# A change to a kernel

A Trainium2 kernel in Tile for eight cores. Each change is traced through the code before it is run; then its result is given, and at the end why.

## The inputs

From the reference program:

~~~python
D_MODEL = 1024
BATCH = 1
SEQ = 1024
DEPTH = 1
DEC_BATCH = 1
DEC_SEQ = 256
PAST_LEN = 128
N_META = 16
ATTN_WIDTH = 512
HYENA_WIDTH = D_MODEL - ATTN_WIDTH
N_HEADS = 4
QK_NOPE = 128
QK_ROPE = 64
V_HEAD = ATTN_WIDTH // N_HEADS
Q_LORA = 256
KV_LORA = 128
ROPE_BASE = 10000.0
Q_BLOCK = 128
HYENA_ORDER = 2
SHORT_CONV = 3
FILTER_EMB = 33
FILTER_BANDS = (FILTER_EMB - 1) // 2
FILTER_HIDDEN = 64
N_FILTERS = HYENA_ORDER * 2 * HYENA_WIDTH
DECAY_TARGET = 1e-2
FAST_DECAY_PCT = 0.3
SLOW_DECAY_PCT = 1.5
D_FF = 4 * D_MODEL
NORM_EPS = 1e-6
IN_COLS = Q_LORA + KV_LORA + QK_ROPE + (HYENA_ORDER + 1) * HYENA_WIDTH
kernel_name = "hymba_mla_hyena_encoder"
~~~

The reference program's inputs, by name, type and shape, before any split over the cores:

~~~text
x_prompt: bfloat16 [1, 1024, 1024]
x_sample: bfloat16 [1, 256, 1024]
meta_tokens: bfloat16 [16, 1024]
pre_mix_g: bfloat16 [1, 1024]
w_in: bfloat16 [1, 1024, 1984]
q_norm_g: bfloat16 [1, 256]
w_uq: bfloat16 [1, 256, 768]
kv_norm_g: bfloat16 [1, 128]
w_ukv: bfloat16 [1, 128, 1024]
conv_w: bfloat16 [1, 3, 1536]
f_w1: bfloat16 [1, 33, 64]
f_b1: bfloat16 [1, 64]
f_freq: bfloat16 [1, 64]
f_w2: bfloat16 [1, 64, 64]
f_b2: bfloat16 [1, 64]
f_w3: bfloat16 [1, 64, 2048]
f_decay: bfloat16 [1, 2048]
hy_bias: bfloat16 [1, 2, 512]
attn_out_g: bfloat16 [1, 512]
hy_out_g: bfloat16 [1, 512]
w_o: bfloat16 [1, 1024, 1024]
post_mix_g: bfloat16 [1, 1024]
pre_mlp_g: bfloat16 [1, 1024]
w_ff1: bfloat16 [1, 1024, 4096]
w_ff2: bfloat16 [1, 4096, 1024]
post_mlp_g: bfloat16 [1, 1024]
~~~

## The kernel

This version passes the check below. Parts that the changes do not touch are left out, as marked.

~~~python
import numpy as np
from concourse import mybir
import concourse.bass as bass
from concourse.replica_groups import get_cc_xor_peer_info
F32, BF, F16 = mybir.dt.float32, mybir.dt.bfloat16, mybir.dt.float16
ACT = mybir.ActivationFunctionType
OP = mybir.AluOpType
AX = mybir.AxisListType
GROUP = [list(range(8))]
EPS = 1e-6
LP, LS = 1040, 272
TP, NTP, TS, NTS = 106, 5, 72, 2
WP, WS = TP * NTP, TS * NTS
HC = WP // 2
CU = WP + 2 + WS + 2
SOFF = WP + 2
SB_ = 1045
SIZES = {
    'wu': (3072, 0, 6),
    'hjs': (1024, 8, 8),
    'hjp': (1024, 8, 8),
    'xo1': (2048, 0, 0),
# ... lines 23 to 100 left out
    'kss': (512, 2, 7),
    'PT': (8192, 2, 7),
    'PTm': (1024, 2, 7),
    'sm': (160, 2, 7),
    'mxm': (16, 2, 7),
    'smeta': (256, 2, 7),
    'Pt0': (4160, 2, 7),
    'Pt1': (2080, 0, -1),
    'cx': (1024, 2, 7),
    'oS': (2560, 0, -1),
    'qas': (256, 2, 7),
    'qrs': (256, 2, 7),
    'Ps': (544, 2, 7),
    'PTs': (768, 2, 7),
    'cxs': (256, 2, 7),
    'sqo': (1280, 0, -1),
    'ro': (640, 2, 7),
    'mx': (2560, 2, 9),
# ... lines 119 to 140 left out
    'hbA': (1024, 9, 9),
    'hbB': (1024, 9, 9),
    'hbS': (512, 9, 9),
    'zgA': (2048, 11, 12),
    'zgB': (2048, 11, 12),
    'zgS': (1024, 11, 12),
    'oA': (1024, 11, 12),
    'oB': (1024, 11, 12),
    'oSm': (512, 11, 12),
    'gA': (8192, 10, 12),
    'gB': (8192, 10, 12),
    'gS': (4096, 10, 12),
    'dgc': (2304, 1, 6),
    'hid': (10240, 10, 11),
}
INSIDE = {'wqr': ('PT', 0), 'wukT': ('PT', 2048), 'qn': ('PT', 3072), 'qt': ('PT', 4352), 'Pt1': ('Pt0', 2080), 'oS': ('Pt0', 0), 'sqo': ('Pt0', 2560)}
def _plan():
    placed, offs = [], {}
    for nm, (n, a, b) in sorted(SIZES.items(), key=lambda kv: (-(kv[1][2] - kv[1][1] >= 6), -kv[1][0])):
        if nm in INSIDE:
            continue
        n = (n + 31) // 32 * 32
        cands = sorted([0] + [o + m for o, m, _, _ in placed])
        for o in cands:
            if all(o + n <= o2 or o2 + m2 <= o or b < a2 or b2 < a for o2, m2, a2, b2 in placed):
                break
        placed.append((o, n, a, b))
        offs[nm] = o
    for nm, (host, o) in INSIDE.items():
        offs[nm] = offs[host] + o
    return offs
def input_shard_spec():
    every = ("core_a", "core_b", "hbm")
    return {"x_prompt": (None, every, None), "x_sample": (None, every, None), "hy_bias": (None, None, every)}
def _dft(L, T, nt, rows):
    W, H = T * nt, L // 2
# ... lines 177 to 188 left out
    for m in (ci, si):
        m[H:] = 0
    out = np.zeros((6, rows, nt, W), np.float16)
    for q, m in enumerate((ce, se, co, so, ci, si)):
        out[q, :T] = m.reshape(nt, T, W).transpose(1, 0, 2)
    return out
def _feats(L, pos):
    t = np.clip(pos, 0, None) / (L - 1.0)
    w = 2.0 * np.pi * pos / L
    f = np.linspace(1e-4, 15, 16)[:, None]
    return np.concatenate([t[None], np.cos(f * w[None]), -np.sin(f * w[None])], 0)
def _tables():
# ... lines 201 to 205 left out
    for L, T, nt, o in ((LP, TP, NTP, 0), (LS, TS, NTS, 5)):
# ... lines 207 to 212 left out
    e64 = np.eye(64)
    fold = np.block([[e64, e64], [e64, -e64]])
    dup = np.block([[e64, e64], [e64, e64]])
    mats = np.concatenate([eye, -eye, fold, dup], 1).astype(np.float16)
    inv = 1.0 / (10000.0 ** (np.arange(0, 64, 2) / 64.0))
    rope = np.zeros((8, 128, 176), np.float32)
    for r in range(8):
        pos = np.concatenate([16 + 128 * r + np.arange(128), 16 + 32 * r + np.arange(32), np.arange(16)])
        ang = pos[None, :] * inv[:, None]
        c, s = np.cos(ang), np.sin(ang)
        rope[r] = np.concatenate([c, c, -s, s], 0)
    q = np.arange(128)
    pats = np.concatenate([(q[:, None] % m == q[None, :] % m) for m in (64, 32)], 1).astype(np.float32)
    return feats, tv, mats, rope, pats
ORDER = (
    "ks k0 hs hp u1 la wt u0 at ta u2 k1 mi u2 la la la hp la la u2 u2 u2 la u0 hp u0 u2 u0 at ta ta ta "
    "ta u1 hs hs hp hp ta at ta ta ta ta ta u0 ks at ta at at ta ta k0 k0 hp hp at hp ta ks ks ks ks hs "
    "ks hs hp hs hp hp hs hs u0 hs hp hp at at at h3 h0 h0 hs hs h0 h0 h0 hs hs h1 wt h2 k1 hs at at hs "
    "hs h1 at at at h1 h1 u1 h2 h2 h2 u1 k1 hp hp h2 hp h1 h3 h3 hp hp h3 h3 u1 hp at hp hp at u1 wt wt "
    "wt hs at hs hs hs at w3 at w3 mi mi mi "
).split()
def _span(a):
    (ps, pn), rest = a.ap[0], a.ap[1:]
    p0, f0 = divmod(a.offset, ps) if ps else (0, a.offset)
    lo = f0 + sum(min(0, st * (n - 1)) for st, n in rest)
    hi = f0 + sum(max(0, st * (n - 1)) for st, n in rest) + 1
    return p0, p0 + pn, lo, hi
class _Model:
    def __init__(self):
        self.clk = {"pe": 0.0, "act": 0.0, "dve": 0.0, "pool": 0.0}
        self.writes, self.reads, self.avail, self.slots = {}, {}, {}, {}
        self.last = 0.0
        self.owner = {}
    def slot(self, kind, n, name):
        self.owner[name] = {}
        q = self.slots.setdefault(kind, [])
        if len(q) >= n:
            self.avail[name] = self.released(q[-n])
        q.append(name)
    def released(self, name):
        return max([r[4] for r in self.reads.get(name, [])] + [w[4] for w in self.writes.get(name, [])] + [0.0])
    def free(self, kind, n):
        q = self.slots.get(kind, [])
        return self.released(q[-n]) if len(q) >= n else 0.0
    def land(self, a, t):
        self.writes.setdefault(a.name, []).append((*_span(a), t, "dma"))
    def psum_owner(self, eng, ins, t):
        for a in ins:
            if a.name in self.owner:
                for who, e in self.owner[a.name].items():
                    if who != eng:
                        t = max(t, e + 0.13)
        return t
    def run(self, eng, outs, ins, cost):
        t = self.clk[eng]
        for group, tables in ((ins, (self.writes,)), (outs, (self.writes, self.reads))):
            for a in group:
                p0, p1, lo, hi = _span(a)
                t = max(t, self.avail.get(a.name, 0.0))
                for table in tables:
                    for q0, q1, l2, h2, e, who in table.get(a.name, ()):
                        if q0 < p1 and p0 < q1 and l2 < hi and lo < h2:
                            t = max(t, e + (0.0 if who == eng == "pe" else 0.12 if who == eng else 0.15))
        if eng != "pe":
# ... lines 277 to 284 left out
        for a in outs:
            sp = _span(a)
            inside = lambda r: sp[0] <= r[0] and r[1] <= sp[1] and sp[2] <= r[2] and r[3] <= sp[3]
            for table in (self.writes, self.reads):
                table[a.name] = [r for r in table.get(a.name, ()) if not inside(r)]
            self.writes[a.name].append((*sp, end, eng))
        if eng != "pe":
            self.last = max(self.last, end)
        return end
class _Engine:
    MODELLED = {"matmul", "activation", "copy", "mul", "tensor_copy", "tensor_tensor", "tensor_scalar", "scalar_tensor_tensor", "tensor_reduce", "reciprocal", "memset"}
    def __init__(self, real, name, model):
        self.real, self.nm, self.model = real, name, model
    def __getattr__(self, op):
# ... lines 299 to 301 left out
        def call(*args, **kw):
            aps = [a for a in args if isinstance(a, bass.AP)]
            outs, ins = aps[:1], aps[1:]
            for k_, a in kw.items():
                if isinstance(a, bass.AP):
                    (outs if k_ in ("out", "accum_out") else ins).append(a)
# ... lines 308 to 315 left out
            elif self.nm == "act":
                cost = (0.05 if op in ("copy", "mul") else 0.16) + 0.00083 * cols + (0.09 if len(outs) > 1 else 0)
            else:
                wide = any(a.dtype == F32 for a in outs + ins if a.ap[1:] and int(np.prod([n for st, n in a.ap[1:]])) > 1)
                cost = (0.06 if cols > 4 else 0.12) + cols * (0.00105 if wide else 0.00053)
                if self.nm == "pool":
                    cost = 0.1 + cols * (0.0014 if op != "tensor_scalar" else 0.0037)
            self.model.run(self.nm, outs, ins, cost)
            return f(*args, **kw)
        return call
def kernel(tc, ins, outs):
    nc = tc.nc
    feats_np, tv_np, mats_np, rope_np, pats_np = _tables()
    d_dp = nc.inline_tensor(_dft(LP, TP, NTP, 112), name="dft_p")
    d_ds = nc.inline_tensor(np.ascontiguousarray(_dft(LS, TS, NTS, 80).transpose(1, 0, 2, 3)), name="dft_s")
    d_feats = nc.inline_tensor(feats_np, name="feats_c")
    d_tv = nc.inline_tensor(tv_np, name="tv_c")
    d_mats = nc.inline_tensor(mats_np, name="mats_c")
    d_rope = nc.inline_tensor(rope_np, name="rope_c")
    d_pats = nc.inline_tensor(pats_np, name="pats_c")
    sync = nc.sync
    model = _Model()
    act, dve, pool, pe = (_Engine(e, n_, model) for e, n_ in ((nc.scalar, "act"), (nc.vector, "dve"), (nc.gpsimd, "pool"), (nc.tensor, "pe")))
    def mm(out, lhsT, rhs, start=True, stop=True, skip=False):
        return pe.matmul(out, lhsT, rhs, start=start, stop=stop, skip_group_check=skip)
    from contextlib import ExitStack
    es = ExitStack()
    with es:
# ... lines 344 to 349 left out
        rl = es.enter_context(tc.sbuf_pool(name="rl", bufs=3))
        ps1 = es.enter_context(tc.psum_pool(name="ps1", bufs=4))
        ps2 = es.enter_context(tc.psum_pool(name="ps2", bufs=2))
        big = es.enter_context(tc.sbuf_pool(name="big", bufs=1))
        offs = _plan()
        made = {}
        def TL(shape, dt, name, first=True):
            if name in made:
                return made[name]
            n = (2 if dt != F32 else 4) * int(np.prod(shape[1:]))
            assert n <= SIZES[name][0], (name, n)
            made[name] = big.tile(shape, dt, name=name, tag=name, offset=offs[name])
            return made[name]
        pending = {}
        def bank():
            q = model.slots.get("b", [])
            if len(q) >= 4 and q[-4] in pending:
                pending[q[-4]]()
            t = ps1.tile([128, 512], F32, name="bk", tag="bk")
            model.slot("b", 4, t[:].name)
            return t
        def dbl():
            t = ps2.tile([128, 2, 512], F32, name="db", tag="db")
            model.slot("d", 2, t[:].name)
            return t
        SYNC_DEP = mybir.DependencyInfo(mybir.DependencyClass.Sync, mybir.DependencyReason.DATA)
        chain = []
        def after(inst, other):
            tc.add_manual_dep(inst.ins, other.ins.name, SYNC_DEP, reason="load order")
        def bulk(out, in_, gate=None):
            i_ = sync.dma_start(out=out, in_=in_)
            if len(chain) >= 3:
                after(i_, chain[-3])
            if gate is not None:
                after(i_, gate)
            chain.append(i_)
            return i_
        mats = cst.tile([128, 512], F16, name="mats")
        I16, NI16, FM, DUP = (mats[:, 128 * i:128 * (i + 1)] for i in range(4))
        ones = cst.tile([128, 512], BF, name="ones")
        dve.memset(ones[:], 1.0)
        epsT = cst.tile([128, 1], F32, name="epsT")
# ... lines 392 to 397 left out
        vecB = TL([11, 128], BF, name="vecB")
        vecC = TL([32, 128], BF, name="vecC")
        tv = TL([128, 21], F32, name="tv")
        ft = TL([33, 2, WP + WS], F16, name="ft")
# ... lines 402 to 408 left out
        vrow = {}
        def rows(q, tile_, base, lst):
            rowi = 0
            for nm, n in lst:
                q.dma_start(out=tile_[rowi:rowi + n, :], in_=ins[nm][0].rearrange("(k p) -> k p", p=128))
                vrow[nm] = base + rowi
                rowi += n
        sync.dma_start(out=xo1[:], in_=ins["x_prompt"][0, :, :])
        act.dma_start(out=mats[:], in_=d_mats[:, :])
        rows(act, vecA, 0, (("pre_mix_g", 8),))
        dve.memset(fw2[:], 0.0)
        sync.dma_start(out=xo2[0:32, :], in_=ins["x_sample"][0, :, :])
        sync.dma_start(out=xo2[32:48, :], in_=ins["meta_tokens"][:, :])
        def load_wc(hf):
            sync.dma_start(out=wc[:, hf:hf + 4, 0:448], in_=ins["w_in"][0, hf * 128:(hf + 4) * 128, 0:448].rearrange("(k p) c -> p k c", p=128))
        load_wc(0)
        pid = sync.partition_id()
        sync.dma_start(out=dcr[:], in_=ins["f_decay"][:, :].rearrange("k (q c) -> k q c", q=4)[:, :, bass.ds(pid * 64, 64)])
        def load_wu(g):
            sync.dma_start(out=wu[:, :, g, :],
                           in_=ins["w_in"][0, :, 448 + 512 * g:448 + 512 * (g + 1)].rearrange("(k p) c -> p k c", p=128)[:, :, bass.ds(pid * 64, 64)])
# ... lines 430 to 434 left out
        vrow["conv"], vrow["hyb"] = 11, 20
        def strips(gate):
            cw = ins["conv_w"][0].rearrange("j (g c) -> j g c", g=3)
            after(sync.dma_start(out=vecB[0:9, 0:64], in_=ins["conv_w"][0].rearrange("j (g c) -> (j g) c", g=3)[:, bass.ds(pid * 64, 64)]), gate)
            for j in range(3):
                sync.dma_start(out=vecB[3 * j:3 * j + 3, 64:128], in_=cw[2 - j, :, bass.ds(pid * 64, 64)])
            sync.dma_start(out=vecB[9:11, :].rearrange("o (r c) -> o r c", r=2), in_=ins["hy_bias"][0].unsqueeze(1).to_broadcast([2, 2, 64]))
            load_wu(0)
            for hf in (0, 64):
                sync.dma_start(out=fw3[hf:hf + 64, :, :],
                               in_=ins["f_w3"][0].rearrange("k (q c) -> k q c", q=4)[:, :, bass.ds(pid * 64, 64)])
            load_wu(1)
            sync.dma_start(out=rope[:], in_=d_rope[bass.ds(pid, 1), :, :].rearrange("a p c -> (a p) c"))
        def pool_loads():
            for i, nm in enumerate(("f_b1", "f_freq", "f_b2")):
                pool.dma_start(out=vecF[i:i + 1, :].rearrange("p (r c) -> p r c", r=2), in_=ins[nm][:, :].unsqueeze(1).to_broadcast([1, 2, 64]))
            pool.dma_start(out=ft[:], in_=d_feats[:, :, :])
        vrow["q_norm_g"], vrow["kv_norm_g"] = 8, 10
        vt = cst.tile([128, 64], F32, name="vt")
        vtF = cst.tile([128, 4], F32, name="vtF")
        def flip(dst, src, n):
            b_ = bank()
            mm(b_[:, 0:n], src[:, :], I16[0:n, 0:n])
            dve.tensor_copy(dst, b_[:, 0:n])
        def V(nm, i=0, n=1):
            return vt[:, vrow[nm] + i:vrow[nm] + i + n]
        def warm(n):
            b_ = bank()
            for _ in range(n):
                mm(b_[:, :], ones[:, 0:128], ones[:, :])
        def colnorm(dst, sq_parts, n, dim):
            b_ = bank()
            for i, sp in enumerate(sq_parts):
                mm(b_[:, 0:n], ones[:, 0:128], sp, start=i == 0, stop=i == len(sq_parts) - 1)
            ms = rot_ln.tile([128, 176], F32, name="lg")
            act.activation(ms[:, 0:n], b_[:, 0:n], ACT.Ln, scale=1.0 / dim, bias=epsT[:, 0:1])
            act.activation(dst, ms[:, 0:n], ACT.Exp, scale=-0.5)
        def rstd(dst, src, P, dim):
            ms = rot.tile([128, 1], F32, name="ms")
            act.activation(ms[0:P, :], src, ACT.Ln, scale=1.0 / dim, bias=epsT[0:P, 0:1])
            act.activation(dst, ms[0:P, :], ACT.Exp, scale=-0.5)
        def adv(gen, n=1):
            for _ in range(n):
                if next(gen, gen) is gen:
                    return False
            return True
        streams, names = [], {}
        flags = {}
        def busy(eng, d):
            pass
        kinds = {}
        def named(nm, gen):
            names[id(gen)] = nm
            return gen
        def uses(kind, gen):
            kinds[id(gen)] = kind
            return gen
        def run_streams():
            for o in ORDER:
                if o[0] == "w" and o[1:].isdigit():
                    warm(int(o[1:]))
                    continue
                g_ = next(g_ for g_ in streams if names[id(g_)] == o)
                next(g_, None)
            for g_ in list(streams):
                assert next(g_, None) is None, names[id(g_)]
        TABLES = "natural_log_exp_and_others"
        act.preload_act_table_set(TABLES)
        scr = cst.tile([128, 8, 8], BF, name="scr")
# ... lines 504 to 512 left out
        CF = WP + WS
        MAGIC = 12582912.0
        fpar = cst.tile([128, 3], F32, name="fpar")
# ... lines 516 to 524 left out
        def xnorm(xt, P):
            junk = rot.tile([128, 1024], BF, name="junk")
            ss = rot.tile([128, 1], F32, name="ss")
            act.activation(junk[0:P, :], xt[0:P, :], ACT.Square, accum_out=ss[0:P, :])
            rs = rot.tile([128, 1], F32, name="rs")
            rstd(rs[0:P, :], ss[0:P, :], P, 1024)
            return rs
        def xscale(xt, P, c0, rs):
            dg = rot.tile([128, 128], F16, name="dg")
            dve.tensor_scalar(dg[0:P, 0:P], I16[0:P, 0:P], rs[0:P, :], None, OP.mult)
            for kk in range(2):
                b = bank()
                for k in range(4):
                    mm(b[:, k * P:(k + 1) * P], xt[0:P, (kk * 4 + k) * 128:(kk * 4 + k + 1) * 128], dg[0:P, 0:P])
                i_ = dve.tensor_tensor(aown[:, kk * 4:kk * 4 + 4, c0:c0 + P], b[:, 0:4 * P].rearrange("p (k t) -> p k t", k=4),
                                       V("pre_mix_g", kk * 4, 4).unsqueeze(2).to_broadcast([128, 4, P]), OP.mult)
            return i_
# ... lines 542 to 552 left out
        def decay(dst, T, o, i):
            for ab in range(2):
                bias = tv[0:T, 14 + o + i:15 + o + i] if ab else 0.0
                act.activation(dst[:, i, ab, :], adc[0:T, :], ACT.Exp, scale=tv[0:T, 7 * ab + o + i:7 * ab + o + i + 1], bias=bias)
# ... lines 557 to 567 left out
        def wrap_in(pieces, bias):
            for pt, lo, n in pieces:
                act.activation(fy[:, lo:lo + n], pt, ACT.Identity, scale=fpar[:, 0:1], bias=bias)
        def wrap():
            dve.tensor_scalar(fr[:], fy[:], MAGIC, MAGIC, OP.add, OP.subtract)
            dve.tensor_tensor(fy[:], fy[:], fr[:], OP.subtract)
# ... lines 574 to 606 left out
        act.preload_act_table_set(TABLES)
        model.clk["act"] += 1.28
        sq1 = TL([128, 2, 160], BF, name="sq1")
        act.activation(sq1[:].rearrange("p m t -> p (m t)"), cq[:, 0:320], ACT.Square)
        cc.wait_inc(cc.sems[0], n1, acquire=[aTp])
        cc.wait_inc(cc.sems[1], n2, acquire=[aTs])
        model.land(aTp, 13.0)
        model.land(aTs, 14.6)
        rq = TL([128, 160], F32, name="rq")
        rk = TL([128, 176], F32, name="rk")
# ... lines 617 to 620 left out
        pats = cst.tile([128, 256], F32, name="pats")
        def latents():
            yield "at", 14.0
            flip(vt[:, 8:11], vecK, 3)
            flip(vt[:, 11:22], vecB, 11)
            colnorm(rk[:], [sq2[:]], 176, 128)
            for q in (2, 5, 8):
                dve.tensor_scalar(dgc[:, q, :], I16, V("conv", q), None, OP.mult)
            flags["dgc2"] = model.last + 0.13
            yield 0.1, ()
            dve.tensor_tensor(kvo[:, 1, :], ck[:, 176:352], rope[:], OP.mult)
            k_done = dve.scalar_tensor_tensor(kvo[:, 0, :], ck[:, 0:176], V("kv_norm_g"), rk[:], OP.mult, OP.mult)
            n3 = cc.remote_dma_broadcast_einops(kva[:], kvo[:, :, 0:160], remote_sem=cc.sems[2], repeat="R p a t -> S p R a t")
            loads(k_done)
            model.last = 0.0
            for i in (1, 2):
                decay(dcP, TP, 0, i)
                flags["decP%d" % i] = model.last + 0.13
            yield 0.1, ()
            colnorm(rq[:], [sq1[:, 0, :], sq1[:, 1, :]], 160, 256)
            for m in range(2):
                dve.scalar_tensor_tensor(cqn[:, m, :], cq[:, m * 160:(m + 1) * 160], V("q_norm_g", m), rq[:], OP.mult, OP.mult)
            for q in (0, 3, 6, 1, 4, 7):
                pool.tensor_scalar(dgc[:, q, :], I16, V("conv", q), None, OP.mult)
            for o_ in range(2):
                pool.tensor_scalar(dgb[:, o_, :], I16, V("hyb", o_), None, OP.mult)
            flags["dgc0"] = flags["dgc1"] = model.clk["pool"] + 0.13
            flags["cqn"] = model.clk["dve"] + 0.13
            model.last = 0.0
            for i in (3, 4):
                decay(dcP, TP, 0, i)
                flags["decP%d" % i] = model.last + 0.13
            yield 0.0, ()
            rows(pool, vecC, 22, (("attn_out_g", 4), ("hy_out_g", 4), ("post_mix_g", 8), ("pre_mlp_g", 8), ("post_mlp_g", 8)))
            pool.dma_start(out=pats[:], in_=d_pats[:, :])
            for i in range(2):
                decay(dcS, TS, 5, i)
            yield 0.0, (), "decS"
            yield "at", 19.0
            cc.wait_inc(cc.sems[2], n3, acquire=[kva[:]])
            model.land(kva[:], 19.0)
            ec.close()
            e2x.append(es.enter_context(ExitStack()))
            e2x.append(e2x[0].enter_context(cs))
            yield 0.0, (), "E1"
        e2x = []
        dp = TL([112, 6, NTP, WP], F16, name="dp")
        dsm = TL([80, 6, NTS, WS], F16, name="dsm")
        wq = TL([128, 2, 768], BF, name="wq")
        wkv = TL([128, 1024], BF, name="wkv")
        wo = TL([128, 8, 1024], BF, name="wo")
        for q in (0, 2):
            bulk(dp[:, q], d_dp[q])
        def loads(gate):
            bulk(wq[:], ins["w_uq"][0].rearrange("(k p) c -> p k c", p=128), gate=gate)
            bulk(wkv[:], ins["w_ukv"][0])
            for q in (1, 3):
                bulk(dp[:, q], d_dp[q])
            t_ = 18.5
            for tl_, d_ in ((dp[:, 0], 1.8), (dp[:, 2], 1.8), (wq[:], 3.0), (wkv[:], 0.8), (dp[:, 1], 1.8), (dp[:, 3], 1.8), (dsm[:], 0.9), (dp[:, 4], 1.8), (dp[:, 5], 1.8)):
                t_ += d_
                model.land(tl_, t_)
            bulk(dsm[:], d_ds[:, :, :, :])
            for q in (4, 5):
                bulk(dp[:, q], d_dp[q])
            for k in range(0, 8, 2):
                bulk(wo[:, k:k + 2, :], ins["w_o"][0, k * 128:(k + 2) * 128, :].rearrange("(k p) c -> p k c", p=128))
        w1 = [None] * 8
        def load_w1(k, gate=None):
            w1[k] = TL([128, 8, 512], BF, name="w1_%d" % k)
            for hf in (0, 4):
                bulk(w1[k][:, hf:hf + 4, :], ins["w_ff1"][0, hf * 128:(hf + 4) * 128, 512 * k:512 * (k + 1)].rearrange("(k p) c -> p k c", p=128), gate=gate)
        xA, xB = TL([128, 512], BF, name="xA"), TL([128, 512], BF, name="xB")
        xS = TL([128, 256], BF, name="xS")
        gmP, glP = TL([128, 512], BF, name="gmP"), TL([128, 512], BF, name="glP")
        gmS, glS = TL([128, 256], BF, name="gmS"), TL([128, 256], BF, name="glS")
        def late_rows():
            for j in range(2):
                for tl, nm in ((gmP, "post_mix_g"), (glP, "post_mlp_g")):
                    sync.dma_start(out=tl[64 * j:64 * (j + 1), :], in_=ins[nm][:, 512 * j:512 * (j + 1)].to_broadcast([64, 512]))
                for tl, r0 in ((xA, 0), (xB, 64)):
                    sync.dma_start(out=tl[64 * j:64 * (j + 1), :], in_=ins["x_prompt"][0, r0:r0 + 64, 512 * j:512 * (j + 1)])
            for j in range(4):
                for tl, nm in ((gmS, "post_mix_g"), (glS, "post_mlp_g")):
                    sync.dma_start(out=tl[32 * j:32 * (j + 1), :], in_=ins[nm][:, 256 * j:256 * (j + 1)].to_broadcast([32, 256]))
                sync.dma_start(out=xS[32 * j:32 * (j + 1), :], in_=ins["x_sample"][0, :, 256 * j:256 * (j + 1)])
        KP = TL([128, 2, 2, WP], F32, name="KP")
        KS = TL([128, 2, 2, WS], F32, name="KS")
        cbs = {}
        def taps(nm, dcs, T, nt, off, do, L, key):
            tap = TL([T, 2, nt, 256], F16, name=nm)
            for i in range(nt):
                if nt == 2 and i == 0:
                    yield "need", "decS"
                if nt > 2 and i > 0:
                    yield "need", "decP%d" % i
                pair = bank(), bank()
# ... lines 718 to 720 left out
                for ab in range(2):
                    dve.tensor_tensor(tap[:, ab, i, :], pair[ab][0:T, 0:256], dcs[:, i, ab], OP.mult)
                model.last = 0.0
                yield 0.2, ()
            eng = dve if nt > 2 else pool
            tq = tap[:].rearrange("p ab i (o d c) -> p ab i o d c", o=2, d=2)
            for o_ in range(2):
# ... lines 728 to 730 left out
            for ab in range(2):
                f_, g_ = tq[:, ab, :, :, 0, :], tq[:, ab, :, :, 1, :]
                eng.tensor_tensor(sd[:, 0, ab], f_, g_, OP.add)
                eng.tensor_tensor(sd[:, 1, ab], f_, g_, OP.subtract)
            fl = lambda a: a.rearrange("p i o c -> p (i o c)")
            for ty in range(2):
                eng.tensor_tensor(fl(cb[:, 2 * ty]), fl(sd[:, ty, 0]), fl(sd[:, ty, 1]), OP.add if ty == 0 else OP.subtract)
                eng.tensor_tensor(fl(cb[:, 2 * ty + 1]), fl(sd[:, ty, 0]), fl(sd[:, ty, 1]), OP.subtract if ty == 0 else OP.add)
            cbs[L] = cb
            yield 0.0, (("dve", 3.0),) if nt > 2 else (("pool", 4.0),), key
        def get(nch):
            return dbl()[:] if nch == 2 else bank()[:].unsqueeze(1)
        def spectra(o_, T, nt, W, D, K, L):
            yield "need", "cb%d" % L
            cb = cbs[L]
            nch = 2 if W > 512 else 1
            cw_ = W // nch
            for ri in range(2):
                t = get(nch)
                for c in range(nch):
# ... lines 751 to 759 left out
        def queries():
# ... lines 761 to 794 left out
            for c in range(2):
                b = bank()
                mm(b[:, 0:320], DUP, qt[:, 2 * c:2 * c + 2, :])
                act.copy(qr[:, 2 * c:2 * c + 2, :].rearrange("p h t -> p (h t)"), b[:, 0:320])
            yield 0.4, (("act", 1.0),), "q"
        U = TL([128, 3, CU], F16, name="U")
        Z = TL([128, 3, CU], F16, name="Z")
        pool.memset(Z[:, :, 0:1], 0.0)
        pool.memset(Z[:, :, CU - 1:CU], 0.0)
        def uproj(g):
            t = dbl()
# ... lines 806 to 826 left out
            dve.tensor_copy(Z[:, g, 1:1 + WP].rearrange("p (c w) -> p c w", c=2), t[:, :, 0:265])
            pool.memset(Z[64:128, g, 1:2], 0.0)
            yield 0.85, (("dve", 0.7),), "zp%d" % g
            b = bank()
            for j in range(3):
                mm(b[:, 0:WS], dgc[:, 3 * j + g, :], U[:, g, SOFF + j:SOFF + j + WS], start=j == 0, stop=j == 2)
            dve.tensor_copy(Z[:, g, SOFF + 1:SOFF + 1 + WS], b[:, 0:WS])
            pool.memset(Z[64:128, g, SOFF + 1:SOFF + 2], 0.0)
            yield 0.25, (("dve", 0.3),), "zs%d" % g
        def hyena(T, nt, W, D, K, base, sfx):
            zin = Z[:, 2, base:base + W]
            nch = 2 if W > 512 else 1
            cw_ = W // nch
            cv_ = lambda a: a.rearrange("p (c w) -> p c w", c=nch)
            yield "need", "z%s2" % sfx
            for o_ in range(2):
                gate = Z[:, o_, base:base + W]
                zf = TL([T, nt, 128], BF, name="zf" + sfx)
                t = get(nch)
                for i in range(nt):
                    mm(t[0:T, i // 4, (i % 4) * 128:(i % 4 + 1) * 128], zin[:, T * i:T * (i + 1)], FM)
                flat = lambda a: a[0:T].rearrange("p b w -> p (b w)")[:, 0:nt * 128].rearrange("p (i c) -> p i c", c=128)
                act.copy(zf[:], flat(t))
                yield 0.35 if nch == 2 else 0.15, (("act", 0.7 if nch == 2 else 0.3),)
                yield "need", "K%s%d" % (sfx, o_)
                pr = TL([128, 4, W], BF, name="pr" + sfx)
                if nch == 1:
                    both = bank()
                for ri in range(2):
                    t = get(nch) if nch == 2 else both[:, 256 * ri:256 * ri + 256].unsqueeze(1)
                    for c in range(nch):
                        for i in range(nt):
                            mm(t[0:64, c, 0:cw_], zf[:, i, 64 * ri:64 * ri + 64], D[0:T, ri, i, c * cw_:(c + 1) * cw_], start=i == 0, stop=i == nt - 1)
                            mm(t[64:128, c, 0:cw_], zf[:, i, 64 - 64 * ri:128 - 64 * ri], D[0:T, 2 + ri, i, c * cw_:(c + 1) * cw_], start=i == 0, stop=i == nt - 1)
                    for q, (xi, ki) in enumerate(((0, 0), (0, 1), (1, 1), (1, 0))):
                        if xi == ri:
                            dve.tensor_tensor(cv_(pr[:, q, :]), t[:, 0:nch, 0:cw_], cv_(K[:, o_, ki, :]), OP.mult)
                    busy("dve", 0.7 if nch == 2 else 0.3)
                    yield 1.4 if nch == 2 else 0.16, (("dve", 0.7 if nch == 2 else 0.3),) if ri else ()
                YT = TL([T, 2, nt, 128], BF, name="YT" + sfx)
                for ri in range(2):
                    t = get(nch)
                    for i in range(nt):
                        ov = t[0:T, i // 4, (i % 4) * 128:(i % 4 + 1) * 128]
                        mm(ov, pr[:, (0, 1)[ri], T * i:T * (i + 1)], I16, start=True, stop=False)
                        mm(ov, pr[:, (2, 3)[ri], T * i:T * (i + 1)], NI16 if ri == 0 else I16, start=False, stop=True)
                    (dve.tensor_copy if ri else act.copy)(YT[:, ri], flat(t))
                yield 1.4 if nch == 2 else 0.5, (("act", 1.2 if nch == 2 else 0.6),)
                t = get(nch)
                for c in range(nch):
                    sl = slice(c * cw_, (c + 1) * cw_)
                    for i in range(nt):
                        st, sp = i == 0, i == nt - 1
                        mm(t[0:64, c, 0:cw_], YT[:, 0, i, 0:64], D[0:T, 0, i, sl], start=st, stop=False)
                        mm(t[64:128, c, 0:cw_], YT[:, 0, i, 64:128], D[0:T, 4, i, sl], start=st, stop=False)
                    for i in range(nt):
                        st, sp = i == 0, i == nt - 1
                        mm(t[0:64, c, 0:cw_], YT[:, 1, i, 64:128], D[0:T, 5, i, sl], start=False, stop=sp)
                        mm(t[64:128, c, 0:cw_], YT[:, 1, i, 0:64], D[0:T, 1, i, sl], start=False, stop=sp)
                PQ = TL([128, W], BF, name="PQ" + sfx)
                act.copy(cv_(PQ[:]), t[:, 0:nch, 0:cw_])
                yield 2.8 if nch == 2 else 0.35, (("act", 0.7 if nch == 2 else 0.35),)
                yield "need", "z%s%d" % (sfx, o_)
                t = get(nch)
                for c in range(nch):
                    sl = slice(c * cw_, (c + 1) * cw_)
                    mm(t[:, c, 0:cw_], dgb[:, o_, :], zin[:, sl], start=True, stop=False)
                    mm(t[:, c, 0:cw_], FM, PQ[:, sl], start=False, stop=True)
                zo = TL([128, W], BF, name="zo%d" % o_ + sfx)
                if o_ == 0:
                    dve.tensor_tensor(cv_(zo[:]), t[:, 0:nch, 0:cw_], cv_(gate), OP.mult)
                else:
                    dve.tensor_tensor(cv_(zo[0:64, :]), t[0:64, 0:nch, 0:cw_], cv_(gate[0:64]), OP.mult)
                    dve.tensor_tensor(cv_(zo[64:128, :])[:, ::-1, ::-1], t[64:128, 0:nch, 0:cw_], cv_(gate[64:128]), OP.mult)
                zin = zo[:]
                yield 0.65 if nch == 2 else 0.2, (("dve", 0.8 if nch == 2 else 0.4),)
            P, L = (128, LP) if nch == 2 else (32, LS)
# ... lines 904 to 913 left out
        SCL = 192.0 ** -0.5
        mx = TL([128, 8, 160], F16, name="mx")
        mixb = {}
        def attention():
# ... lines 918 to 920 left out
            kss = TL([128, 256], F16, name="kss")
            pool.tensor_copy(kss[:].rearrange("p (r t) -> p r t", r=8), kva[:, :, 0, 128:160])
            bm = bank()
            for h in range(4):
# ... lines 925 to 931 left out
            PT = TL([128, 8, 4, 128], F16, name="PT")
            PTm = TL([16, 4, 128], F16, name="PTm")
            def keys(j0):
                b = bank()
                for j in range(j0, min(10, j0 + 4)):
                    src = kva[:, j, 0, 0:128] if j < 8 else kss[:, (j - 8) * 128:(j - 7) * 128]
                    mm(b[:, (j - j0) * 128:(j - j0 + 1) * 128], src, I16)
                n = min(10, j0 + 4) - j0
                if j0 == 8:
                    mm(b[0:16, 256:384], kvo[:, 0, 160:176], I16)
                (act.copy if j0 != 4 else dve.tensor_copy)(kvK[:, j0:j0 + n, :].rearrange("p j c -> p (j c)"), b[:, 0:n * 128])
                if j0 == 8:
                    act.copy(kvM[:], b[0:16, 256:384])
            Pts, sc_, dgs = {}, {}, {}
            def scores(h):
                sc_[h] = []
                for c in range(2):
                    b = bank()
                    mm(b[:], qa[:, h, 0:128], kva[:, 4 * c:4 * c + 4, 0, 0:128], start=True, stop=False)
                    mm(b[:], qr[:, h, 0:128], kva[:, 4 * c:4 * c + 4, 1, 0:128], start=False, stop=True)
                    dve.tensor_reduce(sm[:, h, c:c + 1], b[:], AX.X, OP.max)
                    sc_[h].append(b)
                    pending[b[:].name] = lambda: exps(h)
                dve.tensor_scalar(sm[:, h, 0:1], sm[:, h, 0:1], sm[:, h, 1:2], mxm[:, h:h + 1], OP.max, OP.max)
                dve.tensor_scalar(sm[:, h, 1:2], sm[:, h, 0:1], -SCL, None, OP.mult)
            def exps(h):
                if h in Pts:
                    return
                for b in sc_[h]:
                    pending.pop(b[:].name)
                Pt = TL([128, 1040], F16, name="Pt%d" % (h % 2))
                for c in range(2):
                    act.activation(Pt[:, 512 * c:512 * (c + 1)], sc_[h][c][:], ACT.Exp, scale=SCL, bias=sm[:, h, 1:2], accum_out=sm[:, h, 2 + c:3 + c])
                act.activation(Pt[:, 1024:1040], smeta[:, h, :], ACT.Exp, scale=SCL, bias=sm[:, h, 1:2], accum_out=sm[:, h, 4:5])
                Pts[h] = Pt
            def norms(h):
                dve.tensor_scalar(sm[:, h, 2:3], sm[:, h, 2:3], sm[:, h, 3:4], sm[:, h, 4:5], OP.add, OP.add)
                dve.reciprocal(sm[:, h, 5:6], sm[:, h, 2:3])
                dgs[h] = rl.tile([128, 128], F16, name="dga")
                dve.tensor_scalar(dgs[h][:], I16, sm[:, h, 5:6], None, OP.mult)
            def trans(h):
                Pt = Pts[h]
                dg = dgs[h]
                for c in range(2):
                    b = bank()
                    for j in range(4):
                        mm(b[:, j * 128:(j + 1) * 128], Pt[:, (4 * c + j) * 128:(4 * c + j + 1) * 128], dg[:])
                    (act.copy if c else dve.tensor_copy)(PT[:, 4 * c:4 * c + 4, h, :], b[:].rearrange("p (j q) -> p j q", j=4))
                b = bank()
                mm(b[0:16, 0:128], Pt[:, 1024:1040], dg[:])
                dve.tensor_copy(PTm[:, h, :], b[0:16, 0:128])
            def head(h):
                yield "need", ("att" if h < 2 else "tr%d" % (h - 2))
                scores(h)
                yield 1.05, ()
                exps(h)
                busy("dve", 1.3)
                yield 1.05, (("act", 1.7),), "sc%d" % h
                norms(h)
                yield 0.0, ()
                trans(h)
                busy("act", 0.6)
                yield 0.65, (("dve", 1.0),), "tr%d" % h
# ... lines 995 to 1025 left out
            dg = rot.tile([128, 128], F16, name="dga")
# ... lines 1027 to 1057 left out
                dve.scalar_tensor_tensor(mx[:, h, :], oS[:, h, :], V("attn_out_g", h), ro[:], OP.mult, OP.mult)
            yield 0.4, (("act", 0.6), ("dve", 1.2)), "mx"
        def mixhalf():
            yield "need", "mx"
            for nm, P, c0, n in GR:
                mixb[nm] = bank()
                for k in range(4):
                    for j in range(128 // P):
                        mm(mixb[nm][P * j:P * (j + 1), 0:n], mx[:, k, c0:c0 + P], wo[:, k, j * n:(j + 1) * n], start=k == 0, stop=False)
                yield 1.0, ()
        GR = (("A", 64, 0, 512), ("B", 64, 64, 512), ("S", 32, 128, 256))
        args_p = (TP, NTP, WP, dp, KP, LP)
        args_s = (TS, NTS, WS, dsm, KS, LS)
        def att_all():
            yield "need", "cqn"
            yield "at", 22.5
            yield from queries()
            yield "need", "E1"
            flip(vt[:, 22:54], vecC, 32)
            yield from attention()
        def weights():
            for key in ("zs0", "zs1", "zs2", "cb%d" % LS):
                yield "need", key
            load_w1(0)
            load_w1(1)
            late_rows()
            for k in (2, 3, 4):
                load_w1(k)
            yield 0.0, ()
        cs = tc.collective(replica_groups=GROUP, shared_outs=[hrcs["p"][:], hrcs["s"][:]], sems=2)
        sends = {}
        def send(sfx):
            e2 = e2x[1]
            sends[sfx] = e2.remote_dma_broadcast_einops(hrcs[sfx][:], hsds[sfx][:], remote_sem=e2.sems[0 if sfx == "p" else 1],
                                                        rearrange="R p S c -> S p R c")
        def hyp():
            yield "need", "cqn"
            yield "at", 21.0
            yield from hyena(TP, NTP, WP, dp, KP, 1, "p")
            send("p")
            yield 0.0, ()
        def hys():
            yield from hyena(TS, NTS, WS, dsm, KS, SOFF + 1, "s")
            yield "need", "hsdp"
            send("s")
            yield 0.0, ()
        def then(*gens):
            for g_ in gens:
                yield from g_
        def guarded(key, gen):
            yield "need", key
            yield from gen
        def at(t, gen):
            yield "at", t
            yield from gen
# ... lines 1113 to 1117 left out
            named("ta", at(15.0, uses("bb", then(taps("tapP", dcP, TP, NTP, 0, 0, LP, "cb%d" % LP), taps("tapS", dcS, TS, NTS, WP, 5, LS, "cb%d" % LS))))),
# ... lines 1119 to 1134 left out
        for P, sfx in ((128, "p"), (32, "s")):
            junk = TL([128, 8, 64], BF, name="hj" + sfx)
            st = rot.tile([128, 2], F32, name="hst")
# ... lines 1138 to 1141 left out
        w2 = [TL([128, 4, 1024], BF, name="w2_%d" % k) for k in range(8)]
# ... lines 1143 to 1145 left out
        def late_rows_norm(P, c0, hrc, st):
            rstd(st[0:P, 1:2], st[0:P, 0:1], P, 512)
            dg = rot.tile([128, 128], F16, name="hdg")
            dve.tensor_scalar(dg[0:P, 0:P], I16[0:P, 0:P], st[0:P, 1:2], None, OP.mult)
            return dg
        def late_cols(P, c0, hrc, dg):
            t = bank()
            for j in range(4):
                mm(t[:, j * P:(j + 1) * P], hrc[:, 2 * j:2 * j + 2, :].rearrange("p r c -> p (r c)"), dg[0:P, 0:P])
            dve.tensor_tensor(mx[:, 4:8, c0:c0 + P], t[:, 0:4 * P].rearrange("p (j t) -> p j t", j=4),
                              V("hy_out_g", 0, 4).unsqueeze(2).to_broadcast([128, 4, P]), OP.mult)
        LATE = ((128, 0, hrcs["p"]), (32, 128, hrcs["s"]))
# ... lines 1158 to 1160 left out
        def pat(nm):
            return pats[:, 128:256] if nm == "S" else pats[:, 0:128]
        def square(src, n):
            jk = rl.tile([128, 512], BF, name="jk")
            s_ = rl.tile([128, 1], F32, name="ssq")
            act.activation(jk[:, 0:n], src, ACT.Square, accum_out=s_[:])
            return s_
        def total(s_, nm):
            t_ = dbl()
            mm(t_[:, 0, 0:1], pat(nm), s_[:])
            return t_[:, 0, 0:1]
        def proj(w, src, ks, P, c0, n, out, k0, k1):
            for k in ks:
                for j in range(128 // P):
                    mm(out[P * j:P * (j + 1), 0:n], src[:, k, c0:c0 + P], w(k)[:, j * n:(j + 1) * n], start=k == k0, stop=k == k1)
        f_in = TL([128, 8, 160], BF, name="f_in")
        hres, yg, ssq, rs_, hbf = {}, {}, {}, {}, {}
        def mix_proj(nm, P, c0, n):
            proj(lambda k: wo[:, k, :], mx, range(4, 8), P, c0, n, mixb[nm], 0, 7)
            ssq[nm] = square(mixb[nm][:, 0:n], n)
            yg[nm] = TL([128, n], F32, name="yg" + nm)
            dve.tensor_tensor(yg[nm][:], mixb[nm][:, 0:n], (gmS if nm == "S" else gmP)[:], OP.mult)
        def mix_norm(nm, P, c0, n):
            tt = total(ssq[nm], nm)
            rs_[nm] = rl.tile([128, 1], F32, name="rs1")
            rstd(rs_[nm][:], tt, 128, 1024)
            hbf[nm] = TL([128, n], BF, name="hb" + nm)
            dve.scalar_tensor_tensor(hbf[nm][:], yg[nm][:], rs_[nm][:, 0:1], xg[nm][:], OP.mult, OP.add)
        def mix_cols(nm, P, c0, n):
            nt = n // 128
            t = dbl()
            b = t[:, 0, :]
            for c in range(nt):
                mm(b[:, c * 128:(c + 1) * 128], hbf[nm][:, c * 128:(c + 1) * 128], I16)
            J = 128 // P
            fv = f_in[:, :, c0:c0 + P].rearrange("p (j c) t -> p c j t", j=J)
            gv = V("pre_mlp_g", 0, 8).rearrange("p (j c) -> p c j", j=J)
            bv = b[:, 0:nt * 128].rearrange("p (c j t) -> p c j t", c=nt, j=J)
            for c in range(nt):
                dve.tensor_tensor(fv[:, c], bv[:, c], gv[:, c].unsqueeze(2).to_broadcast([128, J, P]), OP.mult)
# ... lines 1201 to 1216 left out
        def stats(nm, n):
# ... lines 1218 to 1223 left out
            l_ = cst.tile([128, 3], F32, name="lq" + nm)
# ... lines 1225 to 1231 left out
        for step, lo in enumerate(range(0, 32, 3)):
# ... lines 1233 to 1237 left out
            r_ = rl.tile([128, 480], BF, name="r_")
# ... lines 1239 to 1247 left out
        def ff2(nm, P, c0, n):
            ys[nm] = bank()
            proj(w2v, hid, range(16), P, c0, n, ys[nm], 0, 31)
            yield
            proj(w2v, hid, range(16, 32), P, c0, n, ys[nm], 0, 31)
            ssq[nm] = square(ys[nm][:, 0:n], n)
            zgs[nm] = TL([128, n], F32, name="zg" + nm)
            dve.scalar_tensor_tensor(zgs[nm][:], ys[nm][:, 0:n], qv[nm], (glS if nm == "S" else glP)[:], OP.mult, OP.mult)
            yield
        def emit(cc, gi, nm, P, c0, n):
            tt = total(ssq[nm], nm)
            ms = rl.tile([128, 1], F32, name="ms3")
            act.activation(ms[:], tt, ACT.Ln, scale=aq[nm], bias=epsT[:, 0:1])
            rs = rl.tile([128, 1], F32, name="rs3")
# ... lines 1262 to 1272 left out
        def store(nm, P, c0, n):
            for j in range(128 // P):
                if nm == "S":
                    dst = outs[1][0].rearrange("(r t) (j c) -> j t r c", r=8, j=4)[j]
                else:
                    dst = outs[0][0].rearrange("(r ab t) (j c) -> ab j t r c", r=8, ab=2, j=2)[0 if nm == "A" else 1, j]
                (act if j % 2 and nm == "S" else sync).dma_start(out=dst, in_=gat[nm][P * j:P * (j + 1), :, :])
# ... lines 1280 to 1292 left out
~~~

## The check

Each version is built for the chip and then run in the instruction-level simulator with its race detector on. The run must end, and the outputs must be finite and agree with the reference within bounds. A version can fail by a data race, a semaphore race, a deadlock, NaN or inf, wrong values, a read of memory that it has not written, or a refusal by the build. The simulator fills memory that was never written with NaN and refuses most reads of bytes that still belong to an earlier tile. Tile gives a tile its slot at its first write; tiles of one tag take their slots in the order in which the code first writes them, while other ready work may be reordered; a deadlock over slots is found when the kernel is built.

## Change 1, to the kernel above

~~~diff
--- before.py
+++ after.py
@@ -225,11 +225,11 @@
     pats = np.concatenate([(q[:, None] % m == q[None, :] % m) for m in (64, 32)], 1).astype(np.float32)
     return feats, tv, mats, rope, pats
 ORDER = (
-    "ks k0 hs hp u1 la wt u0 at ta u2 k1 mi u2 la la la hp la la u2 u2 u2 la u0 hp u0 u2 u0 at ta ta ta "
-    "ta u1 hs hs hp hp ta at ta ta ta ta ta u0 ks at ta at at ta ta k0 k0 hp hp at hp ta ks ks ks ks hs "
-    "ks hs hp hs hp hp hs hs u0 hs hp hp at at at h3 h0 h0 hs hs h0 h0 h0 hs hs h1 wt h2 k1 hs at at hs "
-    "hs h1 at at at h1 h1 u1 h2 h2 h2 u1 k1 hp hp h2 hp h1 h3 h3 hp hp h3 h3 u1 hp at hp hp at u1 wt wt "
-    "wt hs at hs hs hs at w3 at w3 mi mi mi "
+    "ks u2 wt k0 la at ta mi u1 k1 u0 hs hp u2 ta u0 u2 u2 la la ta u1 u2 u2 ta ta ta ta la ta ta la la "
+    "u1 ta ks ta hp hp at at la hp hs at hs u1 hp ta u1 k0 k0 at ta hp at at hp ta ta u0 k1 u0 u0 u0 u1 "
+    "hp at at at h3 h1 h0 h0 ks k1 ks ks ks h0 hp h0 ks hs h0 hs hp h2 hp at h1 hp hp hs wt wt wt wt hp "
+    "h1 h1 hs hs hs at hp hs hs at h1 h3 hp hs h3 hs at h3 at hp hs h3 hs hp hp at at hp hs hp hs at hs "
+    "at hs hs h2 at h2 w4 mi mi mi h2 h2 "
 ).split()
 def _span(a):
     (ps, pn), rest = a.ap[0], a.ap[1:]
@@ -362,9 +362,6 @@
             return made[name]
         pending = {}
         def bank():
-            q = model.slots.get("b", [])
-            if len(q) >= 4 and q[-4] in pending:
-                pending[q[-4]]()
             t = ps1.tile([128, 512], F32, name="bk", tag="bk")
             model.slot("b", 4, t[:].name)
             return t
@@ -651,8 +648,6 @@
                 decay(dcP, TP, 0, i)
                 flags["decP%d" % i] = model.last + 0.13
             yield 0.0, ()
-            rows(pool, vecC, 22, (("attn_out_g", 4), ("hy_out_g", 4), ("post_mix_g", 8), ("pre_mlp_g", 8), ("post_mlp_g", 8)))
-            pool.dma_start(out=pats[:], in_=d_pats[:, :])
             for i in range(2):
                 decay(dcS, TS, 5, i)
             yield 0.0, (), "decS"
@@ -685,6 +680,8 @@
                 bulk(dp[:, q], d_dp[q])
             for k in range(0, 8, 2):
                 bulk(wo[:, k:k + 2, :], ins["w_o"][0, k * 128:(k + 2) * 128, :].rearrange("(k p) c -> p k c", p=128))
+            rows(sync, vecC, 22, (("attn_out_g", 4), ("hy_out_g", 4), ("post_mix_g", 8), ("pre_mlp_g", 8), ("post_mlp_g", 8)))
+            sync.dma_start(out=pats[:], in_=d_pats[:, :])
         w1 = [None] * 8
         def load_w1(k, gate=None):
             w1[k] = TL([128, 8, 512], BF, name="w1_%d" % k)
@@ -853,13 +850,19 @@
                 if nch == 1:
                     both = bank()
                 for ri in range(2):
-                    t = get(nch) if nch == 2 else both[:, 256 * ri:256 * ri + 256].unsqueeze(1)
-                    for c in range(nch):
-                        for i in range(nt):
-                            mm(t[0:64, c, 0:cw_], zf[:, i, 64 * ri:64 * ri + 64], D[0:T, ri, i, c * cw_:(c + 1) * cw_], start=i == 0, stop=i == nt - 1)
-                            mm(t[64:128, c, 0:cw_], zf[:, i, 64 - 64 * ri:128 - 64 * ri], D[0:T, 2 + ri, i, c * cw_:(c + 1) * cw_], start=i == 0, stop=i == nt - 1)
+                    part = lambda r: both[:, 256 * r:256 * r + 256].unsqueeze(1)
+                    if nch == 2:
+                        ts_ = {ri: get(nch)}
+                    else:
+                        ts_ = {0: part(0), 1: part(1)} if ri == 0 else {}
+                    for r, t in ts_.items():
+                        for c in range(nch):
+                            for i in range(nt):
+                                mm(t[0:64, c, 0:cw_], zf[:, i, 64 * r:64 * r + 64], D[0:T, r, i, c * cw_:(c + 1) * cw_], start=i == 0, stop=i == nt - 1)
+                                mm(t[64:128, c, 0:cw_], zf[:, i, 64 - 64 * r:128 - 64 * r], D[0:T, 2 + r, i, c * cw_:(c + 1) * cw_], start=i == 0, stop=i == nt - 1)
                     for q, (xi, ki) in enumerate(((0, 0), (0, 1), (1, 1), (1, 0))):
                         if xi == ri:
+                            t = ts_[ri] if nch == 2 else part(ri)
                             dve.tensor_tensor(cv_(pr[:, q, :]), t[:, 0:nch, 0:cw_], cv_(K[:, o_, ki, :]), OP.mult)
                     busy("dve", 0.7 if nch == 2 else 0.3)
                     yield 1.4 if nch == 2 else 0.16, (("dve", 0.7 if nch == 2 else 0.3),) if ri else ()
~~~

### Trace

1. The hunks in order.
 - `ORDER` is a new token string. It fixes the code order in which streams request `bk` and `db` tiles and touch shared SBUF tiles.
 - `bank()` loses the three lines that called `pending[q[-4]]()`. This touches tag `bk` (4 slots) and the point where `exps` is emitted.
 - `latents` loses `rows(pool, vecC, ...)` and the `pats` load.
 - `loads` gains the same five row loads and the `pats` load, on `sync`.
 - `hyena` with `nch == 1` writes both halves of `both` at `ri == 0` and reads them at `ri == 0` and `ri == 1`.

2. `vecC` and `pats`: does each load still precede its read? `loads(k_done)` runs at the third `la`. `pats = cst.tile(...)` is made before `latents` is defined, and `vecC = TL([32, 128], BF, ...)` earlier still. `flip(vt[:, 22:54], vecC, 32)` follows `yield "need", "E1"`. Rows 4+4+8+8+8 = 32 fill `vecC`, and `vrow` is set at base 22 as before. The Trainium skill says a casting DMA must be issued from GpSimd. `late_rows` already loads `post_mix_g` on `sync` into a BF tile, and `pats_np` is float32 into an F32 tile. Nothing in the move casts as far as the printed lines show, so this place is sound.

3. `hyena`, sample: W = 144, nt = 2, cw_ = 144. `part(0)` covers columns 0 to 255 and `part(1)` 256 to 511; each uses 144 columns of one bank. Does `start=True` in `part(1)` damage `part(0)`? The Trainium skill says first_mm clears bits over the bank and written quadrants, not data. The groups of `part(0)` are already stopped, and rows 0:64 and 64:128 are different quadrants. At `ri == 1`, `ts_` is `{}` and `t = part(1)` is read; those matmuls were issued at `ri == 0`. For `nch == 2`, `ts_ = {ri: get(nch)}` gives the former tile. The values are unchanged.

4. Are taps fed in time? New `la` trips: the third emits `decP1` and `decP2`, the fourth `decP3` and `decP4`, the fifth `decS`. New `ta` trips: trip 2 is i=0, trip 4 is i=1, trip 8 is i=3, trip 10 is i=4. Three `la` precede the run `ta ta ta ta` (trips 4 to 7), and the fourth precedes trip 8. The prompt `cb` comes at trip 11, before `k0 k0`, and the sample `cb` at trip 15, before the run `ks k1 ks ks ks`. These needs hold.

5. The head streams. `head(h)` yields five times: need, after `scores`, after `exps`, after `norms`, after `trans`. Both strings hold five tokens each of h0, h1, h2 and h3, which matches. In the new string h0 is complete before h1's second token. h1 completes just before h3's second token, as `need tr1` wants. h3 then completes. h2 has one token in the third row, and the rest stand in the tail `hs hs h2 at h2 w4 mi mi mi h2 h2`. So the tail reads: `scores(2)`, one `at` step, `exps(2)`, `warm(4)`, the three `mixhalf` steps, `norms(2)`, `trans(2)`.

6. Could `at` still have steps left after `trans(2)`? Old string: 2+5+5+5+3 = 20 `at` tokens. New string by rows: 1+6+4+7+2 = 20. The h3 token first appears after ten `at` in both, so the heads exist by then. After `ORDER`, `assert next(g_, None) is None` allows only a closing step without a yield. The last `at` therefore reaches the final printed yield of attention, `yield ..., "mx"`, and that token precedes `exps(2)` and `trans(2)`.

7. What does that yield follow? `dve.scalar_tensor_tensor(mx[:, h, :], oS[:, h, :], ...)`. The lines that build `oS` are left out, but they lie before this loop. In the old string the last five `at` tokens all follow the last head token. In the new one, code order writes `oS` and `mx` before `trans(2)` writes `PT[:, :, 2, :]`. A prompt context read of that slice before then would find bytes no one had written as `PT`.

8. Which is met first, that read or a wait? `INSIDE` has `'oS': ('Pt0', 0)` and `'sqo': ('Pt0', 2560)`; `Pt0` has 4160 bytes and `oS` takes 0 to 2559. `exps(2)` uses `"Pt%d" % (h % 2)`, so head 2 returns the same `Pt0` from `made`. `Pt0` therefore has accessors emitted after `oS` is written: the Exp writes of `exps(2)`, and the matmuls of `trans(2)` that read `Pt[:, (4 * c + j) * 128:...]`. `oS` needs those bytes, and `Pt0` is released only after all its accessors.

9. Can the scheduler lift `trans(2)` ahead of `oS`? Its matmuls write fresh `bk` tiles. `mixb["A"]`, `mixb["B"]` and `mixb["S"]` take their `bk` tiles earlier in code, at `mi mi mi`, and tiles of one tag are first written in code order. The first write of `mixb["A"]` is `mm(mixb[nm]..., mx[:, k, c0:c0 + P], ...)`, which reads `mx`, which reads `oS`. The ring is: `oS` waits for `Pt0`; `Pt0` waits for the matmuls of `trans(2)`; those wait for their bank's turn after `mixb["A"]`; that waits for `mx`; `mx` waits for `oS`. No reordering opens it, because each link is a data, release or tag-order dependency.

10. Does removing the `pending` hook matter separately? After `scores(h)` other streams may request four banks before `exps(h)` is emitted. `exps` needs only the two score banks, `sm`, `smeta` and `Pt`. For heads 0, 1 and 3 no later bank is among its inputs. No second ring appears there.

11. Weighing. The ring of steps 8 and 9 does not depend on timing and is found when slots are assigned, before any simulated read. Step 7's early read of head 2's `PT` is the runner-up, should the overlapping placement not be held back by release. The other hunks are sound. The forecast is a deadlock at the build, from head 2's `trans` placed after `mixhalf`.

Verdict before the run: it deadlocks (chance of passing: 5 in 100).

### Result

The version deadlocked.

~~~text
concourse.bass_interp.DeadlockException: Deadlock detected!
Tile oS_1443 (needed by I-1449, InstTensorCopy from kernel.py::324) is waiting for a slot of tag 'oS' (without tag= or offset=, a tile's tag is its name) of pool 'big' (bufs=1); live tiles on the bytes of that tag's free slots: Pt0_984.
Tile gA_1726 (needed by I-1890, InstMemset from kernel.py::324) is waiting for a slot of tag 'gA' (without tag= or offset=, a tile's tag is its name) of pool 'big' (bufs=1); live tiles on the bytes of that tag's free slots: wo_345.
Tile w2_2_1579 (needed by I-1589, InstDMACopy from kernel.py::377) is waiting for a slot of tag 'w2_2' (without tag= or offset=, a tile's tag is its name) of pool 'big' (bufs=1); live tiles on the bytes of that tag's free slots: PT_928.
If tiles on the same bytes must be live at the same time, give one of them other bytes, for example with offset= or a larger ring window.
Core 0, ins I-1471, InstTensorCopy from kernel.py::324 deadlocked waiting for instruction I-1449, InstTensorCopy from kernel.py::324 to start in instruction I-1471
Core 0, ins I-1473, InstActivation from kernel.py::324 deadlocked waiting for instruction I-1471, InstTensorCopy from kernel.py::324 to complete in instruction I-1473
Core 0, ins I-1487, InstMatmult from concourse/kerne
~~~

## Trying a fix

Steps 8 and 9 found it: oS_1443, needed by I-1449, waits for Pt0_984, which head 2 still uses in `trans(2)` after `mi mi mi`. The gA_1726 and w2_2_1579 waits, on wo_345 and PT_928, follow from it. The late `h2` tokens must precede the sixteenth `at`.

~~~diff
--- before.py
+++ after.py
@@ -229,6 +229,6 @@
     "u1 ta ks ta hp hp at at la hp hs at hs u1 hp ta u1 k0 k0 at ta hp at at hp ta ta u0 k1 u0 u0 u0 u1 "
     "hp at at at h3 h1 h0 h0 ks k1 ks ks ks h0 hp h0 ks hs h0 hs hp h2 hp at h1 hp hp hs wt wt wt wt hp "
-    "h1 h1 hs hs hs at hp hs hs at h1 h3 hp hs h3 hs at h3 at hp hs h3 hs hp hp at at hp hs hp hs at hs "
-    "at hs hs h2 at h2 w4 mi mi mi h2 h2 "
+    "h1 h1 hs hs hs at hp hs hs at h1 h3 hp hs h3 hs at h3 at hp hs h3 h2 h2 h2 h2 hs hp hp at at hp hs hp hs at hs "
+    "at hs hs at w4 mi mi mi "
 ).split()
 def _span(a):
~~~

All four heads now finish before the sixteenth `at`, as in the passing string, so `Pt0` has no accessor after `oS`, and the mixing banks come last. Token counts stay at five per head and twenty for `at`. The fourth `dga` tile of `rl` reuses head 0's, already read. The remaining risk is a second fault in the new interleaving or the moved loads that the deadlock hid; the message names no root of that kind. Chance of passing: 87 in 100.

The patched version passed the check.

The pass confirms that head 2's late use of `Pt0` was the root. The patched version was not run on a chip. For the check the patch cures the fault and keeps the other hunks. It gives up head 2's late place. That its tokens "must precede the sixteenth `at`" is not proven: the point that writes `oS` is left out, and no later place was tried. No other printed place needs mending.

## Why change 1 failed

By the check's text a tile takes its slot at its first write, and by the message it waits while a live tile holds those bytes; that tile is released only after all its accessors. In the passing kernel five `at` tokens follow the last head token. Every use of `Pt0` is thus emitted before the `mx` writes and, it seems (the writes of `oS` are left out), before `oS`. In the changed kernel `exps(2)` and `trans(2)` come after the last `at`. `Pt0` was first written earlier in the code, by head 0, so `oS` must wait for its last use, the matmuls of `trans(2)`. Those wait in turn for banks that come after `mixb["A"]`, whose first write needs `mx` and so `oS`.

On a chip. The build stops while the instructions are being ordered, so no program exists and nothing reaches a chip.

The trace in hindsight. The forecast was right. Steps 8 and 9 decided it; the message confirms `oS` waiting on `Pt0`, while the `bk` link stays likely, since no run isolates it. One statement is wrong in step 8: "`Pt0` has 4160 bytes". 4160 is the reserve; the tile `[128, 1040]` in F16 takes 2080, and `Pt1` lies at 2080 to 4159. `oS` therefore overlaps both, and `sqo` (2560 to 3839) only `Pt1`. The ring stands, since the message names only `Pt0`. The counts in steps 4 to 6 hold. Step 7's early read of head 2's `PT` slice rests on left-out context lines and is not run; the patched version emits `trans(2)` before its last five `at`, so lacks that order. Its pass, with those hunks kept, bears out that the moved loads, the sample branch of `hyena` and the dropped `pending` call bring no fault of their own in that order.

To carry over. When a new issue order moves work past a tile that shares bytes with an older tile, check each use of the older tile that is emitted after the new tile's first write: none of them may wait on the new tile. Where every use is emitted before that write, this ring cannot arise.
